# A change to a kernel

A Trainium2 kernel in raw Bass. Each change is traced through the code before it is run; then its result is given, and at the end why.

## The inputs

From the reference program:

~~~python
D_MODEL = 1024
BATCH = 1
SEQ = 256
DEPTH = 2
N_MEM = 256
D_MIX = D_MODEL
CONV_HEADS = 4
CONV_DIM = D_MIX // 4
CONV_WIDTH = 3
REC_HEADS = 4
REC_DIM = D_MIX // 2
REC_HEAD_DIM = REC_DIM // REC_HEADS
REC_EXPAND = 128
REC_FDIM = REC_HEADS * REC_EXPAND
CHUNK = 64
POOL_DIM = D_MIX - CONV_DIM - REC_DIM
POOL_WINDOWS = (2, 4, 8, 16)
POOL_GROUP = POOL_DIM // len(POOL_WINDOWS)
D_IN = 3 * CONV_DIM + 2 * REC_FDIM + 2 * REC_DIM + POOL_DIM
CA_HEADS = 4
CA_HEAD_DIM = D_MODEL // CA_HEADS
D_FF = 2816
ALPHA = (2.0 * DEPTH) ** 0.25
BETA = (8.0 * DEPTH) ** -0.25
LN_EPS = 1e-5
RMS_EPS = 1e-6
DEPTH_2 = 1
PLE_DIM = 256
LRU_WIDTH = D_MODEL
LRU_BLOCKS = 8
LRU_BLOCK = LRU_WIDTH // LRU_BLOCKS
CONV_WIDTH_2 = 4
LRU_C = 8.0
LRU_A_MIN = 0.9
LRU_A_MAX = 0.999
GLA_HEADS = 4
GLA_DK = D_MODEL // 2 // GLA_HEADS
GLA_DV = D_MODEL // GLA_HEADS
GLA_RANK = 16
GLA_TAU = 16.0
GLA_CHUNK = 64
N_EXPERTS = 32
TOP_K = 4
D_FF_2 = D_MODEL
SWIGLU_LIMIT = 7.0
SWIGLU_ALPHA = 1.702
def setup_inputs(seed=0):
    out = dict(first_inputs(seed))
    for name, value in second_inputs(seed + 1).items():
        if name != "x":
            out[name + "_2"] = value
    return out
def setup_inputs(seed=0):
    import zlib
    import numpy as np
    out = dict(_drawn_inputs(seed))
    spreads = {}
    factors = {'rec_norm_g': 4.74,
     'pool_scale': 3.691,
     'ln2_g_2': 8.66,
     'ln2_b_2': 8.146,
     'w_ple_gate_2': 23.656,
     'b_ple_gate_2': 200.0,
     'p_2': 5.97,
     'w_ple_2': 5.932}
    for name, (base, spread) in spreads.items():
        noise = np.random.default_rng([zlib.crc32(name.encode()), seed]).standard_normal(out[name].shape)
        drawn = base * np.exp(spread * noise) if base else spread * noise
        out[name] = __import__('jax').numpy.asarray(drawn.astype(out[name].dtype))
    for name, factor in factors.items():
        out[name] = (out[name] * factor).astype(out[name].dtype)
    return out
~~~

## The kernel

This version passes the check below. Parts that the changes do not touch are left out, as marked.

~~~python
from contextlib import ExitStack, contextmanager
import numpy as np
import concourse.bass as bass
from concourse import mybir
F32 = mybir.dt.float32
F32R = mybir.dt.float32r
U8 = mybir.dt.uint8
ALU = mybir.AluOpType
ACT = mybir.ActivationFunctionType
AX = mybir.AxisListType
P = 128
T = 256
TT = T // P
D = 1024
DT = D // P
LAYERS = 2
FF = 2816
CH = 256
NCH = FF // CH
RING = 12
SLOT = 2048
ALPHA = (2.0 * LAYERS) ** 0.25
ALPHA2 = 2.0 ** 0.25
# ... lines 24 to 29 left out
CAP = 64
# ... lines 31 to 41 left out
WORK = 20804
HDH, HDL, MEMH = Q, PR, MEMT
WH, XH, XL, ML = 6, 9, 10, 11
LNP = {0: KT, 1: PR, 2: KT, 3: IG, "A": IG, "B": IG}
BDOWN, BUPROWS, ROUTER, BEFORE = 5120, TH + 1024, 20000, 20256
EXTRA = (1024, Y, XC, IG, V, R)
CELLS = (6, 7, 8, 9, 10, 11, 0, 1, 12, 13, 2, 3, 4, 5, 14, 15, 16, 17)
TURN = len(CELLS) // 6
TURNS = (EXPERTS - 2) // TURN
# ... lines 51 to 56 stand in the diff
        self.old_place, self.old_per = None, None
        self.slots = {}
        self.iters = {}
    def turn(self):
        self.old_place, self.old_per = self.place, self.per
        self.place, self.per = {}, {}
class Line:
    def __init__(self, book, sem, key, unit=1):
        self.book, self.sem, self.key, self.unit = book, sem, key, unit
        self.n, self.loops = 0, []
    def add(self, name):
        self.n += 1
        assert (self.key, name) not in self.book.place, (self.key, name)
        self.book.place[self.key, name] = (self.n, tuple(self.loops))
        return self.sem
    def at(self, name, plus=0, **iters):
        if self.book.old_place is None:
            return 1
        n, loops = self.book.old_place[self.key, name]
        v = plus + n
        for loop in loops:
            per = self.book.old_per[self.key, loop]
            it = iters[loop] if loop in iters else self.book.iters[loop]
            if per and not (isinstance(it, int) and it == 0):
                v = v + it * per
        return v * self.unit
@contextmanager
def counted(book, eng, name, n, lines, also=None):
    start = [ln.n for ln in lines]
    for ln in lines:
# ... lines 87 to 93 left out
    for ln, s in zip(lines, start):
        ln.loops.pop()
        ln.book.per[ln.key, name] = ln.n - s
        ln.n = s + (ln.n - s) * n
class Fork:
    def __init__(self, book, eng, name, lines):
        self.book, self.eng, self.name, self.lines = book, eng, name, lines
        self.start = [ln.n for ln in lines]
        self.most = list(self.start)
    def end(self, branch, offset):
        for i, ln in enumerate(self.lines):
            self.book.place[ln.key, (self.name, branch)] = (ln.n, ())
            if self.book.old_place is not None:
                ends = [self.book.old_place[ln.key, (self.name, b)][0] for b in ("few", "many")]
                if max(ends) > ln.n:
                    if ln.n > self.start[i]:
# ... lines 110 to 115 stand in the diff
        self.book.place[ln.key, mark + (branch,)] = (ln.n, ())
        if self.book.old_place is not None:
            most = max(self.book.old_place[ln.key, mark + (b,)][0] for b in ("few", "many"))
            if most > ln.n:
                self.eng.wait_ge(ln.sem, ln.n)
                self.eng.sem_inc(ln.sem, most - ln.n)
                ln.n = most
    def join(self, name=None):
        for ln, n in zip(self.lines, self.most):
            ln.n = n
            if name:
                self.book.place[ln.key, name] = (n, ())
# ... lines 128 to 144 left out
def program(nc, book, a):
    book.iters = {}
    with ExitStack() as ctx:
        def sb(name, shape, dt=F32):
            return ctx.enter_context(nc.sbuf_tensor(name, shape, dt))
        def line(name, unit=1):
            return Line(book, ctx.enter_context(nc.semaphore(name)), name, unit)
        with nc.sbuf_tensor("ring", [P, RING, SLOT], F32) as ring, nc.sbuf_tensor("work", [P, WORK], F32) as work:
            pass
        ring_halves = [sb(f"ring_halves{i}", [P, SLOT], F32R) for i in range(RING)]
        work_halves, at = {}, 0
# ... lines 156 to 162 left out
        hn = sb("hn", [P, TT, D])
        hT = sb("hT", [P, DT, T])
        ident = sb("ident", [P, P])
        ones = sb("ones", [P, P])
# ... lines 167 to 172 left out
        stat = sb("stat", [P, TT, 2, 6])
        mv = sb("mv", [P, TT, 2])
        rstd = sb("rstd", [P, TT])
        small = sb("small", [P, 64])
# ... lines 177 to 179 left out
        epsc = sb("epsc", [P, 3])
# ... lines 181 to 183 left out
        ps = ctx.enter_context(nc.psum_tensor("ps", [P, 8, 512], F32))
        loaded = [line(f"loaded{s}", 16) for s in range(RING + len(EXTRA))]
        used = [line(f"used{s}") for s in range(RING + len(EXTRA))]
        emptied = [line(f"emptied{b}") for b in range(8)]
        pe_full = line("pe_full")
        act_done = line("act_done")
        dve_done = line("dve_done")
# ... lines 191 to 194 left out
        h_ready = line("h_ready")
# ... lines 196 to 201 left out
        out_done = line("out_done", 16)
        passed = ctx.enter_context(nc.semaphore("passed"))
        slot_of = book.slots
        order = split_order()
        place_of = {name: n for n, name in enumerate(order)}
        def w(off, size, shape=None, **kw):
            v = work[:, off:off + size]
            return v.rearrange(shape, **kw) if shape else v
# ... lines 210 to 233 left out
        def t_bank(tag, t):
            first = 4 + 2 * t if tag[0] == "B" else 2 * t if tag[0] != 1 else 2 - 2 * t
            return first
        def col(name, i, n=1):
            if name in COLS_EVEN_ODD:
                at = 16 + 8 * (i % 2) + COLS_EVEN_ODD[name] + i // 2
                return cols[:, 2, at:at + 1]
            for b, group in enumerate((COLS1, COLS2, COLS3)):
                at = 0
                for nm, rows in group:
                    if nm == name:
                        return cols[:, b, at + i:at + i + n]
                    at += rows
# ... lines 247 to 254 left out
        def before_ln(tag):
            n, L = tag if len(tag) == 2 else (tag[0], 0)
            return {0: ("x",) if L == 0 else (3, L - 1), 1: (0, L), 2: (1, L), 3: (2, L), "A": (3, LAYERS - 1),
                    "B": ("A",)}[n]
        def cell(s):
            return ring[:, s, :] if s < RING else w(EXTRA[s - RING], SLOT)
# ... lines 261 to 266 stand in the diff
        def plain(eng):
            eng.sem_inc(passed, 1)
        block = ctx.enter_context(nc.Block())
        @block.sync
        def _(sp):
            xin = a["x"].rearrange("a (t p) n -> p (a t) n", p=P)
            sp.dma_start(ident[:], a["c_ident"]).then_inc(x_in[0].add("ident"), 16)
            for t in range(TT):
                sp.dma_start(h[:, t, :], xin[:, t, :]).then_inc(x_in[t].add("x"), 16)
            pos, size = [0], [WH]
            def load(name, src, shape, part=P, **kw):
# ... lines 278 to 288 left out
                sp.wait_ge(used[s].sem, used[s].at(name))
                sp.dma_start(dst, src).then_inc(loaded[s].sem, 16)
            def load_pair(name, second, src):
# ... lines 292 to 295 left out
                for x, i in ((name, s), (second, s2)):
                    used[i].add(x)
                    slot_of[x] = i
                    sp.wait_ge(used[i].sem, used[i].at(x))
                    plain(sp)
                if s < RING:
                    sp.dma_start(ring[:, s:s + 2, :].rearrange("p s n -> p (s n)"), src).then_inc(loaded[s].sem, 16)
# ... lines 303 to 305 left out
                elif s == RING + 2:
                    sp.wait_ge(h_ready.sem, h_ready.at(("h", ("A",))))
                    sp.wait_ge(dve_done.sem, dve_done.at("rows"))
                else:
                    sp.wait_ge(pe_full.sem, pe_full.at(("ple", 1, 1)))
                    sp.wait_ge(dve_done.sem, dve_done.at(("y", "g", 3)))
                lo, step = EXTRA[s - RING], EXTRA[s2 - RING] - EXTRA[s - RING]
                dst = w(lo, 2 * step, "p (s n) -> p s n", s=2)[:, :, 0:SLOT]
                sp.dma_start(dst, src.rearrange("p (s n) -> p s n", s=2)).then_inc(loaded[s].sem, 16)
# ... lines 315 to 318 left out
            def ln_params(tag, g, b, i=0):
                at = LNP[tag[0]]
                sp.wait_ge(h_ready.sem, h_ready.at(("h", before_ln(tag))))
# ... lines 322 to 324 left out
            def params():
                sp.dma_start(cnt[:], a["c_cnt"]).then_inc(prm.add("cnt"), 16)
                sp.dma_start(brout[:], a["b_router_2"]).then_inc(prm.add("brout"), 16)
                def row(name, b, at):
# ... lines 329 to 331 left out
                    sp.dma_start(work[at:at + v.shape[0], Y + b * P:Y + b * P + P], v)\
                        .then_inc(prm.add(("row", name)), 16)
# ... lines 334 to 338 left out
                for nm, at in COLS_EVEN_ODD.items():
                    sp.dma_start(work[at:at + 4, Y + 384:Y + 640], a[nm].rearrange("a (k n) -> (a k) n", n=CH))\
                        .then_inc(prm.add(("row", nm)), 16)
# ... lines 342 to 345 left out
                for L in range(LAYERS):
                    for g in range(4):
                        lo = 64 * (g % 2)
# ... lines 349 to 351 left out
            def ffn(tag, wg, wu, wd):
# ... lines 353 to 356 left out
                def gate(c):
                    load((tag, "gate", c), g[:, L, :, c * CH:c * CH + CH], "p (k n) -> p k n", k=DT)
# ... lines 359 to 440 left out
            sp.wait_ge(dve_done.sem, dve_done.at("scan"))
# ... lines 442 to 445 left out
            sp.dma_start(w(BEFORE, 256), a["c_moe"].rearrange("p a n -> p (a n)")).then_inc(tables.add("before"), 16)
# ... lines 447 to 455 left out
            sp.wait_ge(pe_full.sem, pe_full.at(("O", "g", 3)))
# ... lines 457 to 467 left out
            sp.wait_ge(dve_done.sem, dve_done.at(("y", "g", 3)))
# ... lines 469 to 478 left out
            for j in range(4):
                load(f"pg{j}", rows(wpg, 2 * j), "p (k n) -> p k n", k=2)
            s = pos[0] % RING
            used[s].add("last norm")
            slot_of["last norm"] = s
            sp.wait_ge(used[s].sem, used[s].at("last norm"))
            for i, x in enumerate(("ln2_g_2", "ln2_b_2")):
# ... lines 486 to 497 stand in the diff
                pe.sem_inc(used[s].sem, 1)
            for b in range(8):
                pe.sem_inc(emptied[b].sem, 1)
            def open_bank(b, name):
                emptied[b].add(name)
                pe.wait_ge(emptied[b].sem, emptied[b].at(name))
            def evacuated(b, name):
                pe.wait_ge(emptied[b].sem, emptied[b].at(name, 1))
            def arrived(name, plus=0):
                s = slot_of[name]
                pe.wait_ge(loaded[s].sem, loaded[s].at(name, plus))
                return s
            def release(mm, name):
                mm.then_inc(used[slot_of[name]].sem, 1)
            def full(mm, name):
                mm.then_inc(pe_full.add(name), 1)
# ... lines 514 to 546 left out
            def strip(tag, k):
                return bass.ds(CH * (k // 2) + k % 2, P, step=2) if tag[0] == "A" else slice(k * P, k * P + P)
            def transposes(tag, t, src):
                b = t_bank(tag, t)
                open_bank(b, ("T", tag, t))
                open_bank(b + 1, ("T", tag, t))
                for k in range(DT):
                    if tag != ("x",) and k == 0:
                        pe.wait_ge(dve_done.sem, dve_done.at(("hn half", tag, t)))
                    if tag != ("x",) and k == 4:
                        normed(tag, t)
                    mm = pe.transpose(ps[:, b + k // 4, (k % 4) * P:(k % 4) * P + P], src[:, t, strip(tag, k)],
                                      ident[:])
                full(mm, ("T", tag, t))
            def normed(tag, t):
                pe.wait_ge(dve_done.sem, dve_done.at(("hn", tag, t)))
            def turned_copied(tag, t):
                for b in range(2):
                    evacuated(t_bank(tag, t) + b, ("T", tag, t))
# ... lines 566 to 662 left out
            def level(tag, lv):
# ... lines 664 to 699 left out
            def mix(L):
# ... lines 701 to 716 left out
                for j in range(2):
# ... lines 718 to 720 left out
                    for t in range(TT):
                        if j == 0:
                            open_bank(4 + t, ("ri", L))
                        for k in range(4):
                            tok = slice(t * P, t * P + P)
# ... lines 726 to 990 left out
            def whole_rows(name, lhs, is_first, is_last, here=False):
# ... lines 992 to 998 left out
                mm.then_inc(used[s].sem, 1)
            def gather(name):
                open_bank(2, name)
                for k in range(DT):
                    for t in range(TT):
                        mm = pe.matmul(ps[:, 2, k * CAP:k * CAP + CAP], h[:, t, strip(("A",), k)],
                                       work[:, GS + t * CAP:GS + t * CAP + CAP], start=(t == 0), stop=(t == TT - 1))
                mm.then_inc(pe_full.add(name), 1)
            def combine(name):
                for t in range(TT):
                    for half in range(2):
                        lo = half * CAP
# ... lines 1011 to 1018 stand in the diff
                def gate_up(ph):
                    for x in range(2):
                        open_bank(x, (ph, "gu", x))
                    copied = (ph, "GT") if ph == TAIL[-1] else (ph, "xg")
                    pe.wait_ge(emptied[2].sem, emptied[2].at(copied))
                    for k in range(DT):
                        name = weight(ph, "u", k)
                        s = arrived(name) if k % 2 == 0 else slot_of[name]
                        for x in range(2):
                            for lo, c0 in ((0, 0), (CAP, D)):
                                mm = pe.matmul(ps[lo:lo + CAP, x, :],
                                               work[:, XG + k * CAP:XG + k * CAP + CAP],
                                               cell(s)[:, c0 + 512 * x:c0 + 512 * x + 512],
                                               start=(k == 0), stop=(k == DT - 1))
# ... lines 1033 to 1038 stand in the diff
                    for f in range(4):
                        mm = pe.transpose(ps[:, x, f * P:f * P + P],
                                          gut[:, bass.ds(512 * x + f, P, step=4)], ident[:])
                    full(mm, (ph, "gut", x))
                def gates_turned(ph):
                    open_bank(2, (ph, "GT"))
                    if ph == TAIL[-1]:
                        pe.wait_ge(dve_done.sem, dve_done.at("last gates"))
# ... lines 1047 to 1049 left out
                def down(ph):
                    open_bank(3, (ph, "y"))
                    for j in range(4):
# ... lines 1053 to 1056 left out
                        for kk in range(2):
                            f = 2 * j + kk
                            for half in range(2):
                                mm = pe.matmul(ps[half * CAP:half * CAP + CAP, 3, :],
                                               work[:, ACTS + f * CAP:ACTS + f * CAP + CAP],
                                               cell(s)[:, kk * D + half * 512:kk * D + half * 512 + 512],
                                               start=(f == 0), stop=(f == DT - 1))
                        mm.then_inc(used[s].sem, 1)
                def expert(ph):
                    gate_up(ph)
# ... lines 1067 to 1075 stand in the diff
                    for i in range(TURN):
# ... lines 1077 to 1085 stand in the diff
                        open_bank(bank, (ph, "all", what, j))
                        for pt in range(2):
                            o = c0 + 512 * (j // 2) + 2 * (j % 2) + pt
                            for k in range(DT):
                                s = slot_of[weight(ph, "u", k)]
# ... lines 1091 to 1094 left out
                                if (j, what, pt) == (3, "u", 1):
                                    mm.then_inc(used[s].sem, 1)
# ... lines 1097 to 1111 left out
                    down(ph, 2)
                    down(ph, 3)
                with counted(book, pe, "many", TURNS, emptied + [pe_full], "e"):
                    for i in range(TURN):
# ... lines 1116 to 1136 stand in the diff
            gather("xg0")
            expert_biases()
            pe.wait_ge(dve_done.sem, dve_done.at("most"))
            lines = emptied + [pe_full]
            fork = Fork(book, pe, "experts", lines)
# ... lines 1142 to 1179 stand in the diff
                ins.then_inc(act_done.add(name), 1)
            def mine(name):
                act.wait_ge(act_done.sem, act_done.at(name))
            def copy_out(bank, dst, src=None):
                nc.scalar.copy(dst, ps[:, bank, :] if src is None else src).then_inc(emptied[bank].sem, 1)
            def pe_group(name):
                act.wait_ge(pe_full.sem, pe_full.at(name))
            def bank_empty(b, name):
                act.wait_ge(emptied[b].sem, emptied[b].at(name, 1))
            def high(name):
                s = slot_of[name]
                act.wait_ge(loaded[s].sem, loaded[s].at(name))
                nc.scalar.copy(high_of(name)[:], ring[:, s, :]).then_inc(hi_done.add(name), 1)
# ... lines 1193 to 1197 left out
            def evac_T(tag, t, gname=None, i=None):
                pe_group(("T", tag, t))
                b = t_bank(tag, t)
                tok = slice(t * P, t * P + P)
                if gname is None:
                    copy_out(b, hT[:, 0:4, tok], ps[:, b, :].rearrange("p (k t) -> p k t", k=4))
                    return
                for k in range(4):
                    ins = nc.scalar.activation(hT[:, k, tok], ps[:, b, k * P:k * P + P], ACT.Identity,
                                               bias=col(gname[1], i + k), scale=col(gname[0], i + k))
                ins.then_inc(emptied[b].sem, 1)
            def x_high(tag, t):
# ... lines 1210 to 1212 left out
                tok = slice(t * P, t * P + P)
                done(nc.scalar.copy(xh[:, :, tok], hT[:, :, tok]), ("xhigh", tag, t))
            def root_table():
                nc.scalar.activation(small[:, 61:62], epsc[:, 0:1], ACT.Sqrt)
# ... lines 1217 to 1219 left out
            def ln(tag, gname, i, between=None):
                parts = tail_of(tag)
                for t in range(TT):
                    if t == 1 and between:
                        between()
                    act.wait_ge(dve_done.sem, dve_done.at(("var", tag, t)))
# ... lines 1226 to 1287 left out
            def roots(names, n, eps, bank=0):
                for j, name in enumerate(names):
                    pe_group(name)
                    nc.scalar.activation(work[:, Q + 512 * j:Q + 512 * j + 512], ps[:, bank + j, :], ACT.Sqrt,
                                         bias=epsc[:, eps:eps + 1], scale=1.0 / n).then_inc(emptied[bank + j].sem, 1)
# ... lines 1293 to 1358 left out
            def cross_attention(L):
# ... lines 1360 to 1362 left out
                def expo(hd):
                    b = hd % 2
                    act.wait_ge(dve_done.sem, dve_done.at(("nm", hd, L)))
                    for t in range(TT):
                        ins = nc.scalar.activation(work[:, FQ + 512 * b + t * T:FQ + 512 * b + t * T + T],
                                                   ps[:, b, t * T:t * T + T], ACT.Exp, bias=smax[:, hd, t:t + 1],
                                                   scale=1.0 / 16, accum_out=ssum[:, hd, t:t + 1])
                        if t == 1:
                            ins.then_inc(emptied[b].sem, 1)
                def turned(hd, bank):
# ... lines 1373 to 1458 left out
            for hd in range(HEADS):
# ... lines 1460 to 1463 left out
                ins = nc.scalar.activation(pr[:, hd, :], ps[:, 2 + hd // 2, (hd % 2) * T:(hd % 2) * T + T], ACT.Abs,
                                           bias=col("gla_b_gate_2", hd))
# ... lines 1466 to 1493 left out
            for j in range(4):
# ... lines 1495 to 1499 left out
                nc.scalar.activation(work[:, TH + 512 * (j % 2):TH + 512 * (j % 2) + 512], ps[:, j % 2, :],
                                     ACT.Sigmoid).then_inc(emptied[j % 2].sem, 1)
# ... lines 1502 to 1522 left out
            for t in range(TT):
                act.wait_ge(dve_done.sem, dve_done.at(("rmax", t)))
                done(nc.scalar.activation(work[:, GATES + t * 32:GATES + t * 32 + 32],
                                          work[:, LOGIT + t * 32:LOGIT + t * 32 + 32], ACT.Exp,
                                          bias=small[:, 40 + t:41 + t]), ("rexp", t))
# ... lines 1528 to 1540 left out
            copy_out(2, w(XG, 512))
            def few():
                def expert(ph):
                    pe_group((ph, "gu", 0))
                    copy_out(0, gut[:, 0:512])
                    slot_used(act, weight(ph, "u", DT - 1))
# ... lines 1547 to 1557 stand in the diff
                    copy_out(3, w(YS, 512))
                with counted(book, act, "few", TURNS, [act_done], "e"):
                    for i in range(TURN):
                        expert(i)
                for i in TAIL:
                    expert(i)
            def many():
                def expert(ph):
                    for j in range(4):
                        act.wait_ge(emptied[2 * (j % 2)].sem, emptied[2 * (j % 2)].at((ph, "all", "g", j), 1))
                        done(nc.scalar.activation(w(SG, 512), w(GH, 512), ACT.Sigmoid, scale=SIG_ALPHA), (ph, "sg", j))
                with counted(book, act, "many", TURNS, [act_done], "e"):
                    for i in range(TURN):
# ... lines 1571 to 1605 stand in the diff
            links = [0]
            def done(ins, name):
                ins.then_inc(dve_done.add(name), 1)
            def link(ins):
                links[0] += 1
                name = ("link", links[0])
                ins.then_inc(dve_done.add(name), 1)
                dve.wait_ge(dve_done.sem, dve_done.at(name))
            def mine(name):
                dve.wait_ge(dve_done.sem, dve_done.at(name))
            def pe_group(name):
                dve.wait_ge(pe_full.sem, pe_full.at(name))
            def act_event(name):
                dve.wait_ge(act_done.sem, act_done.at(name))
            def bank_empty(b, name, **iters):
                dve.wait_ge(emptied[b].sem, emptied[b].at(name, 1, **iters))
# ... lines 1622 to 1630 left out
            def evac_T(tag, t, gname=None, i=None):
                pe_group(("T", tag, t))
                b = t_bank(tag, t) + 1
                tok = slice(t * P, t * P + P)
                if gname is None:
                    v.tensor_copy(hT[:, 4:8, tok], ps[:, b, :].rearrange("p (k t) -> p k t", k=4))\
                        .then_inc(emptied[b].sem, 1)
                    return
                for k in range(4):
                    ins = v.tensor_scalar(hT[:, 4 + k, tok], ps[:, b, k * P:k * P + P], col(gname[0], i + 4 + k),
                                          col(gname[1], i + 4 + k), ALU.mult, ALU.add)
                ins.then_inc(emptied[b].sem, 1)
            def x_low(tag, t):
                tok = slice(t * P, t * P + P)
# ... lines 1645 to 1658 left out
            def ln(tag, gname, i, alpha, between=None):
                parts = tail_of(tag)
                dve.wait_ge(h_ready.sem, h_ready.at(("h", before_ln(tag))))
# ... lines 1662 to 1776 left out
            def mix(L):
# ... lines 1778 to 1818 left out
                def gated(j):
                    bank_empty(j, ("ms", "r", j, L))
                    link(v.reciprocal(work[:, Q + 512 * j:Q + 512 * j + 512], work[:, Q + 512 * j:Q + 512 * j + 512]))
                    for uu in range(2):
                        u = 2 * j + uu
                        ins = v.scalar_tensor_tensor(out=work[:, FQ + u * T:FQ + u * T + T],
                                                     in0=ps[:, obank("r", j), uu * T:uu * T + T],
                                                     scalar=col("rec_norm_g", L * 4 + u),
                                                     in1=work[:, Q + u * T:Q + u * T + T], op0=ALU.mult, op1=ALU.mult)
                    ins.then_inc(emptied[obank("r", j)].sem, 1)
                    bank_empty(obank("r", j), ("O", r, j))
                    bank_empty(j, (f"rg{j}", L))
                    done(v.tensor_tensor(work[:, Y + 512 + 512 * j:Y + 1024 + 512 * j],
                                         work[:, Y + 512 + 512 * j:Y + 1024 + 512 * j],
                                         work[:, FQ + 512 * j:FQ + 512 * j + 512], ALU.mult), ("y", "r", j, L))
# ... lines 1834 to 2028 left out
            dve.wait_ge(lnp_in.sem, lnp_in.at((("A",), 1)))
            done(v.tensor_tensor(h[:, 1, :], hn[:, 1, :], w(LNP["A"], D), ALU.mult), "scaled")
# ... lines 2031 to 2042 left out
            done(v.tensor_tensor(h[:, 1, :], h[:, 1, :], w(LNP["A"] + D, D), ALU.add), "rows")
# ... lines 2044 to 2065 left out
            def few():
                def expert(ph, e):
                    dve.wait_ge(pe_full.sem, pe_full.at((ph, "gut", 0), -1))
                    for t in range(TT):
                        pos, _, gate = of_expert(e, t)
# ... lines 2071 to 2075 left out
                    for x in range(2):
# ... lines 2077 to 2084 left out
                        v.tensor_tensor(tiles(uh), gu[:, :, CAP:P], bu, ALU.add).then_inc(emptied[x].sem, 1)
# ... lines 2086 to 2088 left out
                        dve.wait_ge(act_done.sem, act_done.at((ph, "sig", x)))
# ... lines 2090 to 2096 left out
            def many():
                pe_group("bd")
                dve.wait_ge(h_ready.sem, h_ready.at(("h", ("A",))))
                mine("rows")
                biases_out()
                def swish(ph, e, j):
# ... lines 2103 to 2123 left out
                    dve.wait_ge(act_done.sem, act_done.at((ph, "sg", j)))
                    done(v.tensor_tensor(work[:, ACTT + 512 * j:ACTT + 512 * j + 512], uh, sg, ALU.mult), (ph, "act", j))
                def expert(ph, e):
# ... lines 2127 to 2135 left out
                    for b in range(4, 8):
                        bank_empty(b, (ph, "moe"))
                with counted(book, dve, "many", TURNS, [dve_done], "e") as e:
                    for i in range(TURN):
# ... lines 2140 to 2200 stand in the diff
            def done(ins, name):
                ins.then_inc(pool_done.add(name), 1)
            def link(ins):
                name = ("link", pool_done.n)
                ins.then_inc(pool_done.add(name), 1)
                pool.wait_ge(pool_done.sem, pool_done.at(name))
            def residual(tag):
# ... lines 2208 to 2211 left out
                for t in range(1 if tag[0] == "A" else TT):
                    pool.wait_ge(dve_done.sem, dve_done.at(("hn", tag, t)))
                    link(g.tensor_tensor(h[:, t, :], hn[:, t, :], w(at, D), ALU.mult))
                    ins = g.tensor_tensor(h[:, t, :], h[:, t, :], w(at + D, D), ALU.add)
                    if t == 1 or tag[0] == "A":
                        ins.then_inc(h_ready.add(("h", tag)), 1)
                pool.wait_ge(h_ready.sem, h_ready.at(("h", tag)))
            pool.wait_ge(x_in[0].sem, x_in[0].at("x"))
            pool.wait_ge(x_in[1].sem, x_in[1].at("x"))
            pool.sem_inc(h_ready.add(("h", ("x",))), 1)
# ... lines 2222 to 2263 left out
LOGIT, CHOSEN, GATES, GT, POS, GS, GG, TOP = 0, 64, 128, 192, 448, 640, 768, 20512
IOTA = BEFORE + P
BUP, GGT, XG, YS, ACTS = 3072, 3584, 4096, 4608, 5120
GH, UH, SG = 6144, 6656, 7168
ACTT, SGB = 3584, 11776
# ... lines 2269 to 2303 left out
~~~

## The check

Each version is built for the chip and then run in the instruction-level simulator with its race detector on. The run must end, and the outputs must be finite and agree with the reference within bounds. A version can fail by a data race, a semaphore race, a deadlock, NaN or inf, wrong values, a read of memory that it has not written, or a refusal by the build. The simulator fills memory that was never written with NaN and refuses most reads of bytes that still belong to an earlier tile.

## Change 1, to the kernel above

~~~diff
--- before.py
+++ after.py
@@ -51,6 +51,7 @@
 TAIL = (TURN, TURN + 1)
 PTOK, PTURN, PLE = AA, AA + 512, TH
 FIRST_PAIR = WH
+PARTS = ((0, 0, 512), (0, 512, 512), (1, 0, 512), (1, 512, 256), (1, 768, 256))
 class Book:
     def __init__(self):
         self.place, self.per = {}, {}
@@ -110,6 +111,9 @@
                         self.eng.wait_ge(ln.sem, ln.n + offset[i])
                     self.eng.sem_inc(ln.sem, max(ends) - ln.n)
             self.most[i] = max(self.most[i], ln.n)
+            ln.n = self.start[i]
+    def close(self):
+        for i, ln in enumerate(self.lines):
             ln.n = self.start[i]
     def level(self, branch, ln):
         mark = (self.name, "level")
@@ -261,6 +265,7 @@
         def weight(i, what, k):
             return ("moe", i, what, k)
         gut = hT[:].rearrange("p k t -> p (k t)")
+        rows_of = gut[:, 1024:1536]
         def slot_used(eng, name, plus=0, **iters):
             s = slot_of[name]
             eng.wait_ge(used[s].sem, used[s].at(name, plus + 1, **iters))
@@ -486,12 +491,10 @@
                 sp.dma_start(ring[:, s, i * D:i * D + D], a[x][0:1, :].to_broadcast([P, D]))\
                     .then_inc(loaded[s].add("last norm" if i else "last norm scale"), 16)
             out = a["out"].rearrange("a (t p) n -> p (a t) n", p=P)
-            for t in range(TT):
-                for half in range(2):
-                    c = slice(half * 512, half * 512 + 512)
-                    sp.wait_ge(dve_done.sem, dve_done.at(("out", t, half)))
-                    sp.dma_start(out[:, t, c], h[:, t, c]).then_inc(out_done.add((t, half)), 16)
-            sp.wait_ge(out_done.sem, 64)
+            for t, lo, n in PARTS:
+                sp.wait_ge(dve_done.sem, dve_done.at(("out", t, lo, "few")))
+                sp.dma_start(out[:, t, lo:lo + n], h[:, t, lo:lo + n]).then_inc(out_done.add((t, lo)), 16)
+            sp.wait_ge(out_done.sem, 16 * len(PARTS))
         @block.tensor
         def _(pe):
             for s in range(RING + len(EXTRA)):
@@ -1011,8 +1014,8 @@
                         mm = pe.matmul(ps[:, 4 + 2 * t + half, :], work[lo:lo + CAP, GGT + t * P:GGT + t * P + P],
                                        work[lo:lo + CAP, YS:YS + 512], start=False, stop=False,
                                        skip_group_check=True)
-                    if name == "end few":
-                        full(mm, (name, t))
+                        if name == "end few":
+                            full(mm, (name, t, half))
                 if name != "end few":
                     full(mm, name)
             def few():
@@ -1033,6 +1036,21 @@
                             if k == DT - 1 and x == 0:
                                 full(mm, (ph, "gu", 0))
                         mm.then_inc(used[s].sem, 1)
+                def gather_rows(ph):
+                    open_bank(2, (ph, "xg"))
+                    for t in range(TT):
+                        for half in range(2):
+                            mm = pe.matmul(ps[half * CAP:half * CAP + CAP, 2, :],
+                                           work[:, GS + t * CAP:GS + t * CAP + CAP],
+                                           h[:, t, half * 512:half * 512 + 512], start=(t == 0), stop=(t == TT - 1))
+                    full(mm, (ph, "xg"))
+                def rows_turned(ph):
+                    evacuated(2, (ph, "xg"))
+                    open_bank(0, (ph, "xgt"))
+                    for b in range(4):
+                        mm = pe.transpose(ps[:, 0, b * P:b * P + P],
+                                          rows_of[:, bass.ds(CH * (b // 2) + b % 2, P, step=2)], ident[:])
+                    full(mm, (ph, "xgt"))
                 def turned(ph, x):
                     pe.wait_ge(emptied[x].sem, emptied[x].at((ph, "gu", x), 1))
                     emptied[x].add((ph, "gut", x))
@@ -1067,9 +1085,11 @@
                     turned(ph, 0)
                     if ph != TAIL[-1]:
                         pe.wait_ge(sel_ready.sem, sel_ready.at((ph, "sel")))
-                        gather((ph, "xg"))
+                        gather_rows(ph)
                     turned(ph, 1)
                     combine((ph, "back"))
+                    if ph != TAIL[-1]:
+                        rows_turned(ph)
                     gates_turned(ph)
                     down(ph)
                 with counted(book, pe, "few", TURNS, emptied + [pe_full], "e"):
@@ -1077,9 +1097,11 @@
                         expert(i)
                 for i in TAIL:
                     expert(i)
+                gate_bias("few", 0)
                 evacuated(3, (TAIL[-1], "y"))
-                fork.level("few", pe_full)
                 combine("end few")
+                for b in (1, 2, 3):
+                    gate_bias("few", b)
             def many():
                 def gate_up(ph, j):
                     for what, bank, c0 in (("g", 2 * (j % 2), 0), ("u", 2 * (j % 2) + 1, D)):
@@ -1116,21 +1138,61 @@
                         expert(i)
                 for i in TAIL:
                     expert(i)
-                fork.level("many", pe_full)
                 for t in range(TT):
                     for half in range(2):
                         b = 4 + 2 * t + half
                         open_bank(b, "summed")
                         mm = pe.matmul(ps[:, b, :], ident[:], hn[:, t, half * 512:half * 512 + 512],
                                        start=True, stop=True)
-                    full(mm, ("end many", t))
-            def gate_biases(branch):
+                        full(mm, ("end many", t, half))
+                for b in range(4):
+                    gate_bias("many", b)
+            def gate_bias(branch, b):
                 row = arrived("bpg")
-                for b in range(4):
-                    open_bank(b, ("pg", branch))
-                    o = 512 * (b % 2)
-                    mm = pe.matmul(ps[:, b, :], ones[0:1, :], ring[0:1, row, o:o + 512], start=True, stop=False)
-                mm.then_inc(used[row].sem, 1)
+                open_bank(b, ("pg", branch))
+                o = 512 * (b % 2)
+                mm = pe.matmul(ps[:, b, :], ones[0:1, :], ring[0:1, row, o:o + 512], start=True, stop=(b == 3))
+                if b == 3:
+                    mm.then_inc(used[row].sem, 1)
+            def gate_part(t, j, lo, n):
+                s = slot_of[f"pg{j}"]
+                for kk in range(2):
+                    mm = pe.matmul(ps[:, 2 * t + lo // 512, lo % 512:lo % 512 + n], hT[:, 2 * j + kk, t * P:t * P + P],
+                                   ring[:, s, kk * D + lo:kk * D + lo + n], start=False,
+                                   stop=(n == 512 and j == 3 and kk == 1), skip_group_check=(n < 512))
+                return mm
+            def gate_projection(branch):
+                last = ("B", branch)
+                def last_turn(t):
+                    b = t_bank(last, t)
+                    for x in range(2):
+                        open_bank(b + x, ("T", last, t))
+                        pe.wait_ge(dve_done.sem, dve_done.at(("hn" if x else "hn half", last, t)))
+                        for k in range(4):
+                            mm = pe.transpose(ps[:, b + x, k * P:k * P + P], hn[:, t, strip(last, 4 * x + k)], ident[:])
+                        full(mm, ("T half", last, t, x))
+                def turned_part(t, j):
+                    if j in (0, 2):
+                        line = dve_done if j else act_done
+                        pe.wait_ge(line.sem, line.at(("turned", last, t, j)))
+                    else:
+                        b = t_bank(last, t) + j // 2
+                        evacuated(b, ("T", last, t))
+                last_turn(0)
+                for n, j in enumerate((0, 2, 1, 3)):
+                    turned_part(0, j)
+                    arrived(f"pg{j}")
+                    for half in range(2):
+                        mm = gate_part(0, j, 512 * half, 512)
+                    if n == 1:
+                        last_turn(1)
+                full(mm, ("pg", 0, branch))
+                for j in range(4):
+                    turned_part(1, j)
+                for t, lo, n in PARTS[2:]:
+                    for j in range(4):
+                        mm = gate_part(t, j, lo, n)
+                    full(mm, ("pg", t, lo, branch))
             pe.wait_ge(h_ready.sem, h_ready.at(("h", ("A",))))
             pe.wait_ge(dve_done.sem, dve_done.at("rows"))
             pe.wait_ge(sel_ready.sem, sel_ready.at("sel0"))
@@ -1142,38 +1204,12 @@
             n = pe.value_load(most[0:1, 0:1])
             with pe.If(n < CAP + 1):
                 few()
-                gate_biases("few")
-                fork.end("few", [0] * 9)
+                gate_projection("few")
+                fork.close()
             with pe.Else():
                 many()
-                gate_biases("many")
-                fork.end("many", [0] * 9)
-            fork.join("experts done")
-            last = ("B",)
-            def gate_part(t, half, j):
-                s = slot_of[f"pg{j}"]
-                for kk in range(2):
-                    mm = pe.matmul(ps[:, 2 * t + half, :], hT[:, 2 * j + kk, t * P:t * P + P],
-                                   ring[:, s, kk * D + half * 512:kk * D + half * 512 + 512],
-                                   start=False, stop=(j == 3 and kk == 1))
-                return mm
-            transposes(last, 0, hn)
-            turned_copied(last, 0)
-            for j in range(2):
-                arrived(f"pg{j}")
-                for half in range(2):
-                    gate_part(0, half, j)
-            transposes(last, 1, hn)
-            for j in (2, 3):
-                arrived(f"pg{j}")
-                for half in range(2):
-                    mm = gate_part(0, half, j)
-            full(mm, ("pg", 0))
-            turned_copied(last, 1)
-            for half in range(2):
-                for j in range(4):
-                    mm = gate_part(1, half, j)
-                full(mm, ("pg", 1, half))
+                gate_projection("many")
+                fork.close()
         @block.scalar
         def _(act):
             def done(ins, name):
@@ -1547,11 +1583,15 @@
                     copy_out(1, gut[:, 512:1024])
                     if ph != TAIL[-1]:
                         pe_group((ph, "xg"))
-                        copy_out(2, w(XG, 512))
+                        copy_out(2, rows_of)
                     for x in range(2):
                         act.wait_ge(dve_done.sem, dve_done.at((ph, "gh", x)))
                         done(nc.scalar.activation(w(SG + 256 * x, 256), w(GH + 256 * x, 256), ACT.Sigmoid,
                                                   scale=SIG_ALPHA), (ph, "sig", x))
+                    if ph != TAIL[-1]:
+                        pe_group((ph, "xgt"))
+                        copy_out(0, w(XG, 512, "p (x b c) -> p b x c", x=2, b=4),
+                                 ps[:, 0, :].rearrange("p (b x c) -> p b x c", b=4, x=2))
                     pe_group((ph, "GT"))
                     nc.scalar.copy(w(GGT, 256), ps[:, 2, 0:256]).then_inc(emptied[2].sem, 1)
                     slot_used(act, weight(ph, "d", 3))
@@ -1571,35 +1611,44 @@
                         expert(i)
                 for i in TAIL:
                     expert(i)
+            def gated(branch):
+                last = ("B", branch)
+                def evac_last(t):
+                    pe_group(("T half", last, t, 0))
+                    b = t_bank(last, t)
+                    tok = slice(t * P, t * P + P)
+                    for k in range(4):
+                        ins = nc.scalar.activation(hT[:, k, tok], ps[:, b, k * P:k * P + P], ACT.Identity,
+                                                   bias=col("ln2_b_2", k), scale=col("ln2_g_2", k))
+                        if k == 1:
+                            done(ins, ("turned", last, t, 0))
+                    ins.then_inc(emptied[b].sem, 1)
+                root_table()
+                for t in range(TT):
+                    act.wait_ge(dve_done.sem, dve_done.at(("var", last, t)))
+                    done(nc.scalar.activation(rstd[:, t:t + 1], mv[:, t, 1:2], ACT.Sqrt, bias=epsc[:, 0:1]),
+                         ("std", last, t))
+                    if t == 0:
+                        evac_last(0)
+                evac_last(1)
+                nc.scalar.activation(small[:, 62:63], epsc[:, 0:1], ACT.Sigmoid)
+                for t, lo, n in PARTS:
+                    pe_group(("pg", 0, branch) if t == 0 else ("pg", t, lo, branch))
+                    o = t * D + lo
+                    done(nc.scalar.activation(w(SGB + o, n), ps[:, 2 * t + lo // 512, lo % 512:lo % 512 + n],
+                                              ACT.Sigmoid), ("gate", t, lo, branch))
             act.wait_ge(dve_done.sem, dve_done.at("most"))
             fork = Fork(book, act, "experts", [act_done])
             n = act.value_load(most[0:1, 0:1])
             with act.If(n < CAP + 1):
                 few()
-                fork.end("few", [0])
+                gated("few")
+                fork.close()
             with act.Else():
                 many()
-                fork.end("many", [0])
-            fork.join()
-            root_table()
-            for t in range(TT):
-                act.wait_ge(dve_done.sem, dve_done.at(("var", ("B",), t)))
-                done(nc.scalar.activation(rstd[:, t:t + 1], mv[:, t, 1:2], ACT.Sqrt, bias=epsc[:, 0:1]),
-                     ("std", ("B",), t))
-                if t == 0:
-                    evac_T(("B",), t, ("ln2_g_2", "ln2_b_2"), 0)
-            evac_T(("B",), 1, ("ln2_g_2", "ln2_b_2"), 0)
-            nc.scalar.activation(small[:, 62:63], epsc[:, 0:1], ACT.Sigmoid)
-            def gate(t, half):
-                b = 2 * t + half
-                nc.scalar.activation(w(SGB + 512 * b, 512), ps[:, b, :], ACT.Sigmoid).then_inc(emptied[b].sem, 1)
-            pe_group(("pg", 0))
-            gate(0, 0)
-            gate(0, 1)
-            for half in range(2):
-                pe_group(("pg", 1, half))
-                gate(1, half)
-            act.wait_ge(out_done.sem, 64)
+                gated("many")
+                fork.close()
+            act.wait_ge(out_done.sem, 16 * len(PARTS))
         @block.vector
         def _(dve):
             v = nc.vector
@@ -2140,61 +2189,74 @@
                         expert(i, e * TURN + i)
                 for i in TAIL:
                     expert(i, TURN * TURNS + i - TURN)
+            def finish(branch):
+                last = ("B", branch)
+                def joined(t, half):
+                    pe_group(("end " + branch, t, half))
+                    c = slice(half * 512, half * 512 + 512)
+                    b = 4 + 2 * t + half
+                    v.scalar_tensor_tensor(out=hn[:, t, c], in0=h[:, t, c], scalar=ALPHA2, in1=ps[:, b, :],
+                                           op0=ALU.mult, op1=ALU.add).then_inc(emptied[b].sem, 1)
+                def statistics(t):
+                    for half in range(2):
+                        b = 4 + 2 * t + half
+                        dve.wait_ge(emptied[b].sem, emptied[b].at(("T", last, t)))
+                        ins = v.bn_stats(stat[:, t, half, :], hn[:, t, half * 512:half * 512 + 512])
+                    link(ins)
+                    done(v.bn_aggr(mv[:, t, :], stat[:, t, :, :].rearrange("p a b -> p (a b)")), ("var", last, t))
+                def apply_rows(t):
+                    act_event(("std", last, t))
+                    link(v.reciprocal(rstd[:, t:t + 1], rstd[:, t:t + 1]))
+                    for half in range(2):
+                        x = hn[:, t, half * 512:half * 512 + 512]
+                        done(v.tensor_scalar(x, x, mv[:, t, 0:1], rstd[:, t:t + 1], ALU.subtract, ALU.mult),
+                             ("hn" if half else "hn half", last, t))
+                def evac_last(t):
+                    pe_group(("T half", last, t, 1))
+                    b = t_bank(last, t) + 1
+                    tok = slice(t * P, t * P + P)
+                    for k in range(4):
+                        ins = v.tensor_scalar(hT[:, 4 + k, tok], ps[:, b, k * P:k * P + P], col("ln2_g_2", 4 + k),
+                                              col("ln2_b_2", 4 + k), ALU.mult, ALU.add)
+                        if k == 1:
+                            done(ins, ("turned", last, t, 2))
+                    ins.then_inc(emptied[b].sem, 1)
+                joined(0, 0)
+                joined(0, 1)
+                statistics(0)
+                joined(1, 0)
+                apply_rows(0)
+                joined(1, 1)
+                evac_last(0)
+                statistics(1)
+                apply_rows(1)
+                evac_last(1)
+                s = slot_of["last norm"]
+                dve.wait_ge(loaded[s].sem, loaded[s].at("last norm"))
+                for t in range(TT):
+                    mine(("hn", last, t))
+                    link(v.tensor_tensor(h[:, t, :], hn[:, t, :], ring[:, s, 0:D], ALU.mult))
+                    done(v.tensor_tensor(h[:, t, :], h[:, t, :], ring[:, s, D:2 * D], ALU.add), ("h", last, t))
+                for t, lo, n in PARTS:
+                    mine(("h", last, t))
+                    act_event(("gate", t, lo, branch))
+                    x = w(SGB + t * D + lo, n)
+                    link(v.tensor_tensor(x, x, w(PLE + t * D + lo, n), ALU.mult))
+                    y = h[:, t, lo:lo + n]
+                    done(v.tensor_tensor(y, y, x, ALU.add), ("out", t, lo, branch))
+            dve.wait_ge(h_ready.sem, h_ready.at(("h", ("A",))))
             fork = Fork(book, dve, "experts", [dve_done])
             n = dve.value_load(most[0:1, 0:1])
             with dve.If(n < CAP + 1):
                 few()
-                fork.end("few", [0])
+                fork.level("few", dve_done)
+                finish("few")
+                fork.close()
             with dve.Else():
                 many()
-                fork.end("many", [0])
-            fork.join()
-            last = ("B",)
-            def joined(t):
-                for half in range(2):
-                    c = slice(half * 512, half * 512 + 512)
-                    v.scalar_tensor_tensor(out=hn[:, t, c], in0=h[:, t, c], scalar=ALPHA2,
-                                           in1=ps[:, 4 + 2 * t + half, :], op0=ALU.mult, op1=ALU.add)\
-                        .then_inc(emptied[4 + 2 * t + half].sem, 1)
-            def statistics(t):
-                for half in range(2):
-                    bank_empty(4 + 2 * t + half, "experts done")
-                    ins = v.bn_stats(stat[:, t, half, :], hn[:, t, half * 512:half * 512 + 512])
-                link(ins)
-                done(v.bn_aggr(mv[:, t, :], stat[:, t, :, :].rearrange("p a b -> p (a b)")), ("var", last, t))
-            def apply_rows(t):
-                act_event(("std", last, t))
-                link(v.reciprocal(rstd[:, t:t + 1], rstd[:, t:t + 1]))
-                for half in range(2):
-                    x = hn[:, t, half * 512:half * 512 + 512]
-                    done(v.tensor_scalar(x, x, mv[:, t, 0:1], rstd[:, t:t + 1], ALU.subtract, ALU.mult),
-                         ("hn", last, t) if half else ("hn half", last, t))
-            dve.wait_ge(h_ready.sem, h_ready.at(("h", ("A",))))
-            pe_group(("end few", 0))
-            joined(0)
-            statistics(0)
-            pe_group(("end few", 1))
-            joined(1)
-            apply_rows(0)
-            statistics(1)
-            evac_T(last, 0, ("ln2_g_2", "ln2_b_2"), 0)
-            apply_rows(1)
-            evac_T(last, 1, ("ln2_g_2", "ln2_b_2"), 0)
-            s = slot_of["last norm"]
-            dve.wait_ge(loaded[s].sem, loaded[s].at("last norm"))
-            for t in range(TT):
-                mine(("hn", last, t))
-                link(v.tensor_tensor(h[:, t, :], hn[:, t, :], ring[:, s, 0:D], ALU.mult))
-                done(v.tensor_tensor(h[:, t, :], h[:, t, :], ring[:, s, D:2 * D], ALU.add), ("h", last, t))
-            for t in range(TT):
-                mine(("h", last, t))
-                for half in range(2):
-                    b = 2 * t + half
-                    bank_empty(b, "experts done")
-                    x = w(SGB + 512 * b, 512)
-                    link(v.tensor_tensor(x, x, w(PLE + 512 * b, 512), ALU.mult))
-                    y = h[:, t, half * 512:half * 512 + 512]
-                    done(v.tensor_tensor(y, y, x, ALU.add), ("out", t, half))
+                fork.level("many", dve_done)
+                finish("many")
+                fork.close()
         @block.gpsimd
         def _(pool):
             g = nc.gpsimd
~~~

### Trace

1. Hunks in order.
- `PARTS`: five output pieces, token tile 1's upper half split into 256 + 256.
- `Fork.close`: resets `ln.n` to the start, with no levelling.
- `rows_of = gut[:, 1024:1536]`: 512 columns of `hT`, k = 4, 5.
- SP: five stores waiting on `("out", t, lo, "few")`, `out_done` 80.
- `combine`: one `full` per (t, half) for `"end few"`.
- `gather_rows` (bank 2), `rows_turned` (bank 0) replace `gather` inside `expert`.
- `few`/`many`: `fork.level` on `pe_full` removed; `gate_bias` per bank, `stop=(b == 3)`.
- `gate_part` takes `lo, n`; `gate_projection` moves into both branches.
- ACT: copy to `rows_of`, new bank 0 copy to `XG`; `gated(branch)`.
- DVE: `finish(branch)` after `fork.level` on `dve_done`.

2. Which branch runs? 256 tokens × 4 / 32 experts gives a mean of 32 against `CAP = 64`, so `few` is the likely branch. The trace follows it.

3. Row layout. `gather_rows` puts columns `half*512 + c` of slot s at partition `half*64 + s`, an output base of 0 or 64. The two groups occupy different quadrants of bank 2. The Trainium skill, "PSUM — Partial Sum Buffer", states that such groups are independent, so the interleaved `start=(t == 0)` is sound.
Transpose b takes columns `256*(b//2) + b%2`, step 2, which is `strip(("A",), b)`; for half 1 the offset 512 equals `strip` of k = 4 + b. Bank 0 then holds (b, x, c). The copy writes `XG` as (x, b, c), so k = 4x + b, the layout `gate_up` reads at `XG + k*CAP`. Values agree.

4. Bank 0 counts per expert. Adds: gu, gut, xgt; increments: ACT copy, DVE `tensor_tensor`, new ACT copy. With gu at place n, gut is n+1, xgt n+2, and the next gu waits n+3, which is the `XG` copy. So `gate_up` no longer depends on `emptied[2]` for `XG`: `open_bank(0, ...)` covers it. For `TAIL[-1]` both add and copy are skipped, and `gate_bias("few", 0)` waits for DVE's increment. Balanced.

5. `copied = (ph, "xg")` waits for the place before the copy of this phase's gather, meaning the previous GT copy; no forward wait arises. `evacuated(2, (ph, "xg"))` waits place + 1, the copy to `rows_of`. `gates_turned` opens at that same value.

6. Deadlock between `rows_turned` and ACT? PE waits for DVE's bank 0 increment, which needs gut 0 and earlier selection writes. ACT issues the xgt copy after both sigmoids, which need `gh` 0 and 1, which need the gut transposes issued before `rows_turned`. `gates_turned` and `down` follow, and ACT's GT copy follows xgt. No cycle.

7. Reuse of `rows_of`. The ACT write for expert e+1 waits `(ph, "xg")` on `pe_full`, a later PE completion than expert e's transposes. Matmuls complete in program order by the Trainium skill, "TensorE: Matmul & The Clock Gate". The `XG` overwrite waits xgt, later than `gate_up`. The first write to `hT` k = 4, 5 follows `(ph, "xg")` too, so earlier PE reads of `hT` are complete. The last, `evac_last` on DVE, waits "T half", after every `rows_turned`, which in turn waited on ACT's write.

8. Shifted `pe_full` places. DVE's `at((ph, "gut", 0), -1)` refers to the event before gut 0, which is unchanged; xgt is added later. `sel_ready` lines, which overwrite `GS`, are left out; `gather_rows` keeps the same name and position as `gather`.

9. Gate biases. Bank 1 opens after DVE's increment, bank 2 after the last GT copy, bank 3 at y + 1, already met by `evacuated(3, ...)`. `combine` writes banks 4 to 7 only. Bank 3's bias carries `stop=True`, and its later matmuls (t = 1, lo = 512, 768) carry `skip_group_check`. Bank 2 (lo = 0, n = 512) stops at j = 3, kk = 1. For t = 0 the order (0, 2, 1, 3) ends on j = 3. The bias wrote all 512 columns on 128 partitions, so the bits are set and both 256-column parts accumulate.

10. Does ACT read bank 3 while PE writes it? PE issues `full(mm, ("pg", 1, 512, branch))` after the eight matmuls into `ps[:, 3, 0:256]`, then at once, with no wait, eight matmuls into `ps[:, 3, 256:512]` for lo = 768. ACT waits `pe_group(("pg", t, lo, branch))` for lo = 512 and reads `ps[:, 3, 0:256]` on all 128 partitions. That wait orders the read after the first group only. Nothing holds the second group: `turned_part(1, j)` waits all come before the loop, and `gate_part` holds no wait. The Trainium skill, "PSUM — Partial Sum Buffer", states that a TensorE write and a ScalarE read in one bank and quadrant collide even at disjoint columns. For t = 1 the earlier code had one `full` per whole bank. This is an unordered pair on bank 3.

11. Partial turns. `("turned", last, t, 0)` fires after k = 0, 1 on ACT; PE then reads `hT` k = 0, 1 only, while ACT reads bank 4 and PE writes banks 0, 1. For j = 2, DVE's k = 4, 5. For j = 1, 3, `evacuated` waits place + 1. `last_turn` writes bank b + 1 while ACT reads b: separate banks.

12. `joined` per half. DVE reads bank 4 + 2t + half after that bank's own matmul, while PE writes the next bank. `statistics` waits the place of `("T", last, t)`, the value that `joined` raises, the same value `open_bank` uses. In the few branch this equals the old "experts done" + 1, given the unprinted `bias` accounting of banks 4 to 7.

13. DVE order. `evac_last(0)` needs `hn` t = 0 (`apply_rows(0)`, earlier) and PE's transposes. ACT runs `evac_last(0)` before std 1; PE's `last_turn(1)` waits `hn half` t = 1, which needs std 1, which needs only var 1 and "T half" 0. This resolves.

14. Removed waits. Gate reads now use `act_done` names in place of `emptied`; each DVE part waits its `act_event`. `fork.level` equalises `dve_done`, so SP's "few" names hold in both branches. Stores cover 512 + 512 + 512 + 256 + 256 of both tiles, five increments, 80. The instruction carrying `used[row]` and each `full` has one increment. `SGB + o` reaches 11776 + 2048, as before.

15. Weighing. Counts, layouts and waits close everywhere except step 10. The pair there is unordered on every schedule in either branch, and it comes at the end of the run, with no earlier fault found. An objection to `stop=(b == 3)` does not follow from printed lines, since the skip flag matches it. The forecast is a PSUM bank conflict on bank 3 between ACT's sigmoid read of columns 0:256 and PE's writes to 256:512.

Verdict before the run: it fails with a data race (chance of passing: 30 in 100).

### Result

The version failed with a data race.

~~~text
PsumBankConflict: PSUM bank conflict (core 0): Activation READ(ps) and the earlier PE WRITE(ps) both use PSUM bank 3, partitions 0-31, and nothing orders them: the earlier instruction is PE instruction #11570 and engine Activation is only synchronized with PE instructions through #11562.
Prior Instruction I-11651 :  PE Matmult out=[dt.float32@ps_set+1792:[[4096, 128], [1, 256]]] in=[dt.float32@ring_set+9984:[[24576, 128], [1, 256]], dt.float32@hT_set+1920:[[2048, 128], [1, 128]]] start_tensor_calc=False stop_tensor_calc=False tile_size=(128, 128) tile_position=(0, 0)  update:S[pe_full]++1
Current Instruction I-14296 : ACT Activation wait:S[pe_full]>=376 out=[dt.float32@work_set+13312:[[20804, 128], [1, 256]]] in=[dt.float32@ps_set+1536:[[4096, 128], [1, 256]], 0, 1, 0] func=ActivationFunctionType.Sigmoid  update:S[act_done]++1
~~~

## Trying a fix

Step 10 found it: ACT #I-14296 reads `ps` from 1536, bank 3 columns 0:256, synchronized through PE #11562; PE #11570, the eighth matmul after that, writes 1792, columns 256:512. ACT's lo = 512 gate must wait for the bank's last event; other printed gates have whole banks.

~~~diff
--- before.py
+++ after.py
@@ -1634,5 +1634,5 @@
                 nc.scalar.activation(small[:, 62:63], epsc[:, 0:1], ACT.Sigmoid)
                 for t, lo, n in PARTS:
-                    pe_group(("pg", 0, branch) if t == 0 else ("pg", t, lo, branch))
+                    pe_group(("pg", 0, branch) if t == 0 else ("pg", t, 768 if lo == 512 else lo, branch))
                     o = t * D + lo
                     done(nc.scalar.activation(w(SGB + o, n), ps[:, 2 * t + lo // 512, lo % 512:lo % 512 + n],
~~~

Both bank 3 sigmoids now follow `("pg", 1, 768, branch)`, after PE's last write to that bank; bank 2 keeps its own event, and all five output pieces stay. No count changes, and PE does not wait for these gates, so no cycle arises. The remaining risk is a second fault in what follows: the last sigmoids, DVE's final parts, the five stores, or the values. Their printed waits and extents agree, so passing is likely. Chance of passing: 88 in 100.

The patched version passed the check.

The run confirms that holding the first bank 3 sigmoid until `("pg", 1, 768, branch)` removes the conflict; the patched version was not run on a chip. The patch cures the fault. It gives up the overlap of that sigmoid with PE's lo = 768 group, and `("pg", 1, 512, branch)` keeps no waiter. "Must" is too strong: PE could instead wait for `("gate", 1, 512, branch)` before that group. That the other printed gates have whole banks is not so for the lo = 768 gate, which reads half of bank 3; it needed no patch because its own event is the bank's last.

## Why change 1 failed

The deciding rule is the one that step 10 cites: two engines in one bank and quadrant collide even at disjoint columns. On a chip, an overlap raises `PSUM_COLLISION` and can give the reader wrong data (not run). Before the change, each signal for token tile 1, `("pg", 1, half)`, followed the last matmul into a whole bank.

The trace in hindsight. Step 10 decided it and holds. Steps 4 and 5 overstate one point: for the first expert, `XG` still comes from `gather("xg0")` through `copy_out(2, w(XG, 512))`, so its `gate_up` depends on the `emptied[2]` wait, and no earlier GT copy exists.

Step 8 left the `sel_ready` lines untraced because they are left out. Step 12 is wrong in its last sentence. `many` also counts `(ph, "moe")` and `"summed"` on banks 4 to 7, and no printed line of `few` counts there, so the old `"experts done"` was the larger count of `many`, to which the old `Fork.end` raised `few`. The new wait uses the count of `few` alone; both waits name the increment that `joined` makes. The patched version leaves the printed lines of both steps unchanged and passes, which settles their order for the simulator in the branch that ran. Step 2's choice of `few` was an estimate from the mean of 32; the message does not name the branch, and both branches call `gate_projection`. The doubt in step 15 over `stop=(b == 3)` is settled for the check: the patched version keeps that line and passes. The trace named no second fault, and the patched version showed none.

To carry over. When a matmul output is split into column pieces that are signalled and evacuated one by one, compute the bank of each piece. If two pieces share a bank and quadrant, check that the read of the first and the writes of the second are ordered, one way or the other.
